# A change to a kernel

A Trainium2 kernel in Tile. Each change is traced through the code before it is run; then its result is given, and at the end why.

## The inputs

From the reference program:

~~~python
D_MODEL = 1024
BATCH = 1
SEQ = 1024
DEPTH = 1
N_META = 16
ATT_HEAD_DIM = 64
ATT_HEADS = D_MODEL // 128
ATT_WIDTH = ATT_HEADS * ATT_HEAD_DIM
Q_BLOCK = 128
SSM_WIDTH = D_MODEL // 2
SSM_GROUP_CH = 16
SSM_GROUPS = SSM_WIDTH // SSM_GROUP_CH
SSM_STATE = 64
DT_MIN = 0.001
DT_MAX = 0.1
IN_COLS = 3 * ATT_WIDTH + SSM_WIDTH + 2 * D_MODEL
MOE_GROUPS = 4
EXPERTS_PER_GROUP = 8
N_EXPERTS = MOE_GROUPS * EXPERTS_PER_GROUP
INNER_TOP_K = 2
EXPERT_FF = D_MODEL // 2
MOE_BLOCK = 128
RMS_EPS = 1e-6
NEG_BIG = -1e30
kernel_name = "hybrid_stickbreak_s5_hmoe_block"
_drawn_inputs = setup_inputs
def setup_inputs(seed: int = 0) -> dict:
    key = jax.random.key(seed)
    ks = jax.random.split(key, 32)
    nrm = jax.random.normal
    f32 = jnp.float32
    D, G, P, C, S = D_MODEL, SSM_GROUPS, SSM_STATE, SSM_GROUP_CH, SSM_WIDTH
    lam_im0 = math.pi * jnp.arange(P, dtype=f32)
    return {
        "x": nrm(ks[0], (BATCH, SEQ, D), f32),
        "meta_tokens": nrm(ks[1], (N_META, D), f32),
        "norm_mix_g": 1.0 + 0.01 * nrm(ks[2], (DEPTH, D), f32),
        "w_in": nrm(ks[3], (DEPTH, D, IN_COLS), f32) * D ** -0.5,
        "ssm_lambda_re": -0.5 + 0.01 * nrm(ks[4], (DEPTH, G, P), f32),
        "ssm_lambda_im": lam_im0 + 0.01 * nrm(ks[5], (DEPTH, G, P), f32),
        "ssm_log_dt": jax.random.uniform(ks[6], (DEPTH, G), f32, math.log(DT_MIN), math.log(DT_MAX)),
        "ssm_b_re": nrm(ks[7], (DEPTH, G, P, C), f32) * (2 * C) ** -0.5,
        "ssm_b_im": nrm(ks[8], (DEPTH, G, P, C), f32) * (2 * C) ** -0.5,
        "ssm_c_re": nrm(ks[9], (DEPTH, G, C, P), f32) * P ** -0.5,
        "ssm_c_im": nrm(ks[10], (DEPTH, G, C, P), f32) * P ** -0.5,
        "ssm_d": nrm(ks[11], (DEPTH, S), f32),
        "ssm_glu_w": nrm(ks[12], (DEPTH, S, S), f32) * S ** -0.5,
        "ssm_glu_b": 0.01 * nrm(ks[13], (DEPTH, S), f32),
        "w_branch_attn": nrm(ks[14], (DEPTH, ATT_WIDTH, D), f32) * ATT_WIDTH ** -0.5,
        "w_branch_ssm": nrm(ks[15], (DEPTH, S, D), f32) * S ** -0.5,
        "w_out": nrm(ks[16], (DEPTH, D, D), f32) * D ** -0.5,
        "norm_ffn_g": 1.0 + 0.01 * nrm(ks[17], (DEPTH, D), f32),
        "router_group_w": nrm(ks[18], (DEPTH, D, MOE_GROUPS), f32) * D ** -0.5,
        "router_group_b": 0.01 * nrm(ks[19], (DEPTH, MOE_GROUPS), f32),
        "router_expert_w": nrm(ks[20], (DEPTH, D, N_EXPERTS), f32) * D ** -0.5,
        "router_expert_b": 0.01 * nrm(ks[21], (DEPTH, N_EXPERTS), f32),
        "expert_w1": nrm(ks[22], (DEPTH, N_EXPERTS, D, EXPERT_FF), f32) * D ** -0.5,
        "expert_w3": nrm(ks[23], (DEPTH, N_EXPERTS, D, EXPERT_FF), f32) * D ** -0.5,
        "expert_w2": nrm(ks[24], (DEPTH, N_EXPERTS, EXPERT_FF, D), f32) * EXPERT_FF ** -0.5,
        "norm_final_g": 1.0 + 0.01 * nrm(ks[25], (D,), f32),
    }
def setup_inputs(seed=0):
    import zlib
    import numpy as np
    out = dict(_drawn_inputs(seed))
    spreads = {}
    factors = {'meta_tokens': 4.266,
     'norm_mix_g': 3.888,
     'ssm_lambda_re': 8.0,
     'ssm_glu_b': 7.956,
     'norm_ffn_g': 2.861,
     'router_group_b': 3.491,
     'router_expert_b': 4.307,
     'norm_final_g': 5.606}
    for name, (base, spread) in spreads.items():
        noise = np.random.default_rng([zlib.crc32(name.encode()), seed]).standard_normal(out[name].shape)
        drawn = base * np.exp(spread * noise) if base else spread * noise
        out[name] = jnp.asarray(drawn.astype(out[name].dtype))
    for name, factor in factors.items():
        out[name] = (out[name] * factor).astype(out[name].dtype)
    return out
~~~

## The kernel

This version passes the check below. Parts that the changes do not touch are left out, as marked.

~~~python
import math
from itertools import chain, islice
from contextlib import ExitStack
import numpy as np
import concourse.bass as bass
import concourse.tile as tile
from concourse import mybir
from concourse._compat import with_exitstack
from concourse.masks import make_identity
F32 = mybir.dt.float32
F32R = mybir.dt.float32r
BF = mybir.dt.bfloat16
# ... lines 13 to 15 left out
OP = mybir.AluOpType
PSUM = bass.MemoryType.PSUM
DRAM = bass.MemoryType.DRAM
D = 1024
S = 1024
NM = 16
L = S + NM
NT = S // 128
KD = D // 128
HD = 64
G = 32
CH = 16
T = 8
NCH = L // T
NE = 32
FF = 512
EPS = 1e-6
BIG = 1.0e30
RN = 12582912.0
OOB = 1 << 24
SSM_STEPS = 24
WA, WB = 20, 28
# ... lines 38 to 44 stand in the diff
CHV = ((0, 272), (272, 656), (656, 1040))
CH2 = ((NM, NM + 512), (NM + 512, L))
def _f(ap):
    return ap.bitcast(F32)
def weave(main, fill, n_main, n_fill):
    done = 0
    for k in range(n_main):
        next(main, None)
        while done * n_main < (k + 1) * n_fill:
            next(fill, None)
            done += 1
def drain(*gens):
    for g in gens:
        for _ in g:
            pass
@with_exitstack
def tile_block(ctx, tc, i, out):
    nc = tc.nc
    V, A, P = nc.vector, nc.scalar, nc.gpsimd
    def pool(c, name, bufs=1, side=None, **kw):
        return c.enter_context(tc.tile_pool(name=name, bufs=bufs, side=side, reuse_waits="tile", **kw))
    def bcast(src, n):
        return bass.AP(tensor=src.tensor, offset=src.offset, ap=[[0, 128], [1, n]])
    con = pool(ctx, "con")
    dr = pool(ctx, "dr", space=DRAM)
    ident = con.tile([128, 128], F32, name="ident")
    make_identity(nc, ident)
# ... lines 72 to 77 stand in the diff
    tab_d = dr.tile([1024, NE * 4], I32, name="tab_d")
    ye_d = dr.tile([2 * S, D], F32, name="ye_d")
    def split(h, l, src, heng=None, leng=None):
        a = (A if heng is None else heng).copy(h, src)
        return a.ins, (V if leng is None else leng).tensor_sub(l, src, _f(h)).ins
    def rstd(p, r, ss, part=None):
        n, w = ss.shape
        a = p.tile([128, w], F32, name=f"rs_a{w}")[:n]
        b = p.tile([128, w], F32, name=f"rs_b{w}")[:n]
        t = p.tile([128, w], I32, name=f"rs_t{w}")[:n]
        V.tensor_scalar(a, ss, 1.0 / D, EPS if part is None else part, op0=OP.mult, op1=OP.add)
        V.tensor_scalar(t, a.bitcast(I32), 1, None, op0=OP.logical_shift_right)
        V.tensor_scalar(r.bitcast(I32), t, -1.0, 1597463007.0, op0=OP.mult, op1=OP.add)
        V.tensor_scalar(a, a, -0.5, None, op0=OP.mult)
        for _ in range(3):
# ... lines 93 to 99 left out
    def scale(other, dst, x, r, g):
        if other:
            A.activation(dst, x, AF.Copy, scale=r)
            P.tensor_mul(dst, dst, g)
        else:
            V.scalar_tensor_tensor(dst, x, r, g, op0=OP.mult, op1=OP.mult)
    def mm3(ps, wh, wl, xh, xl, first, last):
        nc.tensor.matmul(ps, lhsT=wh, rhs=xh, start=first, stop=False)
        nc.tensor.matmul(ps, lhsT=wh, rhs=xl, start=False, stop=False)
        nc.tensor.matmul(ps, lhsT=wl, rhs=xh, start=False, stop=last)
    with ExitStack() as ca:
        ps = pool(ca, "ps", space=PSUM)
        cw = ExitStack()
        wp = pool(cw, "wp", side="right")
        def load_w(srcs, pl=wp, bufs=2):
            r = wp.tile([128, 8, 128], F32, name="wr", bufs=2)
            k0 = 0
            for s in srcs:
                n = s.shape[1]
                nc.sync.dma_start(r[:, k0:k0 + n, :], s)
                k0 += n
            h = pl.tile([128, 8, 128], F32R, name="wh", bufs=bufs)
            l = pl.tile([128, 8, 128], F32R, name="wl", bufs=bufs)
            split(h[:, :k0], l[:, :k0], r[:, :k0])
            return h, l
# ... lines 125 to 131 stand in the diff
            gp = pool(cx, "gp", bufs=2, side="right")
            def proj(col, chunks, evac):
                h, l = load_w([win[:, :, col:col + 128]])
                for n0, n1 in chunks:
                    t = ps.tile([128, 512], F32, name="mm", bufs=2)
                    for k in range(KD):
                        mm3(t[:, :n1 - n0], h[:, k, :], l[:, k, :], xh[:, k, n0:n1], xl[:, k, n0:n1], k == 0, k == KD - 1)
                    evac(t, n0, n1)
                    yield
            def gates(ms):
                for m in ms:
                    def ev_g(t, n0, n1):
                        gt = gp.tile([128, 512], F32, name="gt")
                        A.activation(gt, t, AF.Sigmoid)
                        nc.sync.dma_start(gate_d[m * 128:m * 128 + 128, n0 - NM:n1 - NM], gt)
                    yield from proj(2048 + m * 128, CH2, ev_g)
            gen = gates(range(16))
            with ExitStack() as c2:
                par = pool(c2, "par")
                with ExitStack() as c1:
                    p = pool(c1, "n1", bufs=2)
                    g = p.tile([128, D], F32, name="g", bufs=1)
                    def norms(lu, mark):
# ... lines 155 to 158 left out
                        tp = ps.tile([128, 512], F32, name="qk", bufs=2)
                        for _ in range(WA):
                            nc.tensor.matmul(tp, lhsT=z[:, :128], rhs=z, start=True, stop=True)
                        V.memset(ss, 1.0)
                        for g_, (t0, t1) in enumerate(NG):
                            xs = {}
                            for t in range(t0, t1):
                                n = 128 if t else NM
                                x = xs[t] = p.tile([128, D], F32, name="x", bufs=XB)
                                nc.sync.dma_start(x[:n], i["x"][(t - 1) * 128:t * 128, :] if t else i["meta"])
                                if t == GT:
                                    nc.sync.dma_start(g, bcast(i["norm_mix_g"], D))
                                sq = p.tile([128, D], BF, name="sq", bufs=1)
                                A.activation(sq[:n], x[:n], AF.Square, accum_out=ss[:n, t:t + 1])
                            drain(islice(lu, NL[g_]))
                            rstd(p, r[:, t0:t1], ss[:, t0:t1])
                            for t in range(t0, t1):
                                n, c0 = (128, NM + (t - 1) * 128) if t else (NM, 0)
                                xn = p.tile([128, D], F32, name="xn", bufs=2)
                                scale(NS[t], xn[:n], xs[t][:n], r[:n, t:t + 1], g[:n])
                                for hf in range(2):
                                    tp = ps.tile([128, 4, 128], F32, name="tr", bufs=3)
                                    for q in range(4):
                                        k = hf * 4 + q
                                        nc.tensor.transpose(tp[:, q, :n], xn[:n, k * 128:k * 128 + 128], ident[:n, :n])
                                    ks = slice(hf * 4, hf * 4 + 4)
                                    A.copy(xh[:, ks, c0:c0 + n], tp[:, :, :n])
                                    mark.append(V.tensor_sub(xl[:, ks, c0:c0 + n], tp[:, :, :n],
                                                             _f(xh[:, ks, c0:c0 + n])).ins)
                        yield
                    def load_u():
                        for b in range(4):
                            U.append(load_w([win[:, :, 1536 + b * 128:1664 + b * 128]], p, UB))
                            ut.append(p.tile([128, T, NCH], F32, name="ut", bufs=4))
                            yield
                    def ssm_in():
                        for n0, n1 in CHV:
                            for b in range(4):
                                t = ps.tile([128, 512], F32, name="mm", bufs=2)
                                for k in range(KD):
                                    mm3(t[:, :n1 - n0], U[b][0][:, k, :], U[b][1][:, k, :], xh[:, k, n0:n1], xl[:, k, n0:n1],
                                        k == 0, k == KD - 1)
                                A.copy(ut[b][:, :, n0 // T:n1 // T], t[:, :n1 - n0].rearrange("p (c t) -> p t c", t=T))
                                if n1 == L:
                                    nc.sync.dma_start(u_d[b * 128:b * 128 + 128], ut[b])
                                yield
# ... lines 205 to 207 left out
                    drain(norms(lu, mark))
                    sp_ = ssm_prep(tc, par, i, bcast, prep)
                    si = ssm_in()
                    for _ in range(PRE):
                        next(si)
                    with tc.issue_after(mark[-1]):
                        drain(sp_)
                    drain(si)
                with ExitStack() as c1:
                    sm = ssm(tc, pool(c1, "ssm"), ps, ident, u_d, y_d, prep)
                    weave(sm, gen, SSM_STEPS, SF)
                    drain(sm)
            P.memset(ei, OOB)
            nc.sync.dma_start(tab_d.rearrange("(a p) w -> p a w", p=128), ei[:, None, :].to_broadcast([128, 8, 128]))
# ... lines 222 to 259 stand in the diff
            M = [[mp.tile([128, 4, 512], F32R, name=n, bufs=b).rearrange("p a (b c) -> p (a b) c", b=2) for _ in range(2)]
                 for n, b in MQ]
            wop = [pool(ctx, "wo0"), None]
            wo = i["w_out"].rearrange("(k p) c -> p k c", p=128)
            W = [None, None]
            def load_wo(hf):
                W[hf] = []
                for q in range(4):
                    if hf:
                        hl = [wop[1].tile([128, 2, 512], F32R, name="w1", bufs=8) for _ in range(2)]
                    else:
                        if q % 2 == 0:
                            pg = [wop[0].tile([128, 4, 512], F32R, name="w", bufs=4) for _ in range(2)]
                        hl = [x[:, q % 2 * 2:q % 2 * 2 + 2] for x in pg]
                    W[hf] += [[x[:, k] for x in hl] for k in range(2)]
                    r = wp.tile([128, 2, 512], F32, name="wr", bufs=2)
# ... lines 276 to 306 stand in the diff
                if m >= 2:
                    next(w0, None)
            c5.close()
            wop[1] = pool(ctx, "wo1")
            drain(load_wo(1))
            cw.close()
            rp = pool(ctx, "raw", side="right")
            rt = out_proj(tc, c4, pool, ps, i, ident, M, W, h2_d, hg_d, tab_d, rstd, bcast, con, con3, ei)
    moe(tc, ctx, pool, i, ident, rt, ye_d, tab_d, h2_d, hg_d, split, con, out, rp, mp, *wop, scale)
def ssm_prep(tc, p, i, bcast, out):
    nc = tc.nc
    V, A, P = nc.vector, nc.scalar, nc.gpsimd
    def W(name, shape=(128, G), dt=F32, bufs=1):
# ... lines 320 to 324 left out
    sg, nsg = W("sgn", (128, 1)), W("nsgn", (128, 1))
    V.memset(sg[0:64], 1.0)
    V.memset(sg[64:128], -1.0)
    V.tensor_scalar(nsg, sg, -1.0, None, op0=OP.mult)
    def rnd(o, x, scale):
        V.tensor_scalar(o, x, scale, RN, op0=OP.mult, op1=OP.add)
        V.tensor_scalar(o, o, -RN, None, op0=OP.add)
    def exp(o, x):
# ... lines 333 to 340 left out
        V.tensor_scalar(a, a, 1.0, None, op0=OP.add)
        V.tensor_scalar(k, k, 127.0, 8388608.0, op0=OP.add, op1=OP.mult)
        V.tensor_copy(e, k)
        V.tensor_mul(o, a, _f(e))
    dt, th, z, mag = W("dt"), W("th"), W("z"), W("mag")
    exp(dt, ld)
    yield
# ... lines 348 to 350 left out
    yield
# ... lines 352 to 364 left out
    V.scalar_tensor_tensor(s, s, 1.0, q, op0=OP.add, op1=OP.mult)
# ... lines 366 to 368 left out
    V.tensor_scalar(c, c, 1.0, None, op0=OP.add)
# ... lines 370 to 375 left out
    yield
    Lr, Li = W("Lr", (128, T + 1, G)), W("Li", (128, T + 1, G))
# ... lines 378 to 381 left out
    BA, BB = (W(n, (128, G, CH)) for n in ("BA", "BB"))
    t1, t2 = (BB.rearrange("p g c -> p (g c)")[:, n * 4 * G:(n + 1) * 4 * G].rearrange("p (a g) -> p a g", a=4) for n in range(2))
    n = 1
    while n < T:
# ... lines 386 to 399 left out
    wr, wi, wt = W("wr"), W("wi"), W("wt")
    for _ in range(3):
        V.tensor_mul(wt, s, s)
        V.tensor_mul(wr, c, c)
        V.tensor_mul(wi, c, s)
        V.tensor_sub(c, wr, wt)
        V.tensor_scalar(s, wi, 2.0, None, op0=OP.mult)
    f1, f2 = BA[:, :, 0:8], BA[:, :, 8:16]
    def powers(nm, top, r1, i1):
        R, I = W(nm + "r", (128, G, top + 1)), W(nm + "i", (128, G, top + 1))
# ... lines 410 to 428 left out
    yield
# ... lines 430 to 448 left out
    yield
    X, X2, C1, C2, u1 = (W(n, (128, G, CH)) for n in ("X", "X2", "C1", "C2", "u1"))
    for x, x2, src in ((X, X2, i["b"]), (C1, C2, i["c"])):
        nc.sync.dma_start(x, src)
        nc.sync.dma_start(x2[0:64], src[64:128])
        nc.sync.dma_start(x2[64:128], src[0:64])
# ... lines 455 to 458 left out
    V.tensor_scalar(X2, X2, nsg, None, op0=OP.mult)
# ... lines 460 to 465 left out
    V.tensor_scalar(C1, C1, sg, None, op0=OP.mult)
    V.tensor_scalar(C2, C2, -1.0, None, op0=OP.mult)
    out.update(pa=pa, pb=pb, Lr=Lr, Li=Li, d8=d8, BA=BA, BB=BB, C1=C1, C2=C2, sg=sg, nsg=nsg, dd=dd)
def ssm(tc, p, ps, ident, u_d, y_d, prep):
    nc = tc.nc
    V, A, P = nc.vector, nc.scalar, nc.gpsimd
    pa, pb, Lr, Li, d8, BA, BB, C1, C2, sg, nsg, dd = (
        prep[n] for n in ("pa", "pb", "Lr", "Li", "d8", "BA", "BB", "C1", "C2", "sg", "nsg", "dd"))
    def W(name, shape=(128, G), dt=F32, bufs=1):
# ... lines 475 to 479 left out
    for blk in range(4):
        gs = slice(8 * blk, 8 * blk + 8)
# ... lines 482 to 488 left out
        yield
# ... lines 490 to 498 left out
        yield
        GT, tmp, ET = W("GT", (128, 8, T + 1, CH), bufs=2), W("tmp", (128, 8, T + 1, CH)), W("ET", (128, 8, T, CH))
        V.tensor_mul(GT, bj(C1, T + 1), lj(Lr, T + 1))
        V.tensor_mul(tmp, bj(C2, T + 1), lj(Li, T + 1))
        V.tensor_add(GT, GT, tmp)
        V.tensor_mul(ET, bj(BA, T), lj(Lr, T, True))
        V.tensor_mul(tmp[:, :, :T], bj(BB, T), lj(Li, T, True))
        V.tensor_add(ET, ET, tmp[:, :, :T])
        yield
        E = W("E", (128, 8, 128), bufs=2)
        for g0 in (0, 4):
            tp = ps.tile([128, 4, 128], F32, name="tr", bufs=3)
            for g in range(4):
                nc.tensor.transpose(tp[:, g], ET[:, g0 + g].rearrange("p a b -> p (a b)"), ident)
            A.copy(E[:, g0:g0 + 4], tp)
        KP = W("KP", (CH, 8, 128))
        for g0 in (0, 4):
            tp = ps.tile([128, 4, 128], F32, name="tr", bufs=3)
            for g in range(4):
                nc.tensor.matmul(tp[:CH, g], lhsT=BA[:, 8 * blk + g0 + g], rhs=GT[:, g0 + g, 0:T].rearrange("p a b -> p (a b)"),
                                 start=True, stop=True)
            A.copy(KP[:, g0:g0 + 4], tp[:CH])
        dg = W("dg", (CH, 8, CH))
        V.tensor_mul(dg, dd[:, gs, None].to_broadcast([CH, 8, CH]), ident[:CH, None, :CH].to_broadcast([CH, 8, CH]))
        V.tensor_add(KP[:, :, 0:CH], KP[:, :, 0:CH], dg)
        M = Ms[blk % 2]
        for ti in range(T):
            nc.sync.dma_start(M[ti * CH:ti * CH + CH, :, CH * ti:], KP[:, :, :128 - CH * ti])
        yield
        U = W("U", (128, 8, NCH), bufs=2)
        for ti in range(T):
            nc.sync.dma_start(U[ti * CH:ti * CH + CH],
                                bass.AP(tensor=u_d.tensor, offset=u_d.offset + blk * 128 * L + ti * NCH,
                                        ap=[[L, CH], [CH * L, 8], [1, NCH]]))
        R, m, St = W("R", (128, 8, N)), W("mm_", (128, 8, N)), W("St", (128, 8, N))
        for g0, g1 in ((0, 3), (3, 6), (6, 8)):
            bp = ps.tile([128, 3, N], F32, name="qk", bufs=2)
# ... lines 536 to 541 left out
        V.scalar_tensor_tensor(R, m, sg, R, op0=OP.mult, op1=OP.add)
        yield
# ... lines 544 to 549 left out
        V.scalar_tensor_tensor(R, m, nsg, R, op0=OP.mult, op1=OP.add)
        yield
        Y = W("Y", (128, 8, 128), bufs=1)
        for h in range(2):
            yp = ps.tile([128, 512], F32, name="qk", bufs=2).rearrange("p (a b) -> p a b", a=4)
            for g in range(4):
                gg = h * 4 + g
                nc.tensor.matmul(yp[:, g], lhsT=GT[:, gg, 1:T + 1].rearrange("p a b -> p (a b)"), rhs=R[:, gg, 1:N],
                                 start=True, stop=False)
                nc.tensor.matmul(yp[:, g], lhsT=M[:, gg], rhs=U[:, gg, 2:NCH], start=False, stop=True)
            qq = W("qq", (128, 4, 128))
            A.activation(qq, yp, AF.Square)
            V.tensor_scalar(qq, qq, 0.044715, 1.0, op0=OP.mult, op1=OP.add)
            V.tensor_mul(qq, qq, yp)
            A.activation(qq, qq, AF.Sigmoid, scale=2 * math.sqrt(2 / math.pi))
            V.tensor_mul(Y[:, h * 4:h * 4 + 4], qq, yp)
# ... lines 566 to 572 stand in the diff
    yl = p.tile([128, 4, S], F32R, name="yl", bufs=1)
    yd = y_d.rearrange("f t c -> f (t c)")
    def load(k, q):
        y = p.tile([128, 512], F32, name="y", bufs=2)
        nc.sync.dma_start(y, yd[k * 128:k * 128 + 128, q * 512:q * 512 + 512])
        return y
    for k in range(4):
        for q in range(2):
            c = slice(q * 512, q * 512 + 512)
            split(yh[:, k, c], yl[:, k, c], load(k, q))
    yield
    wg = i["glu_w"].rearrange("(k p) c -> p k c", p=128)
# ... lines 585 to 600 stand in the diff
    V, A, P = nc.vector, nc.scalar, nc.gpsimd
# ... lines 602 to 608 stand in the diff
                a, b = slice(64 * e, 64 * e + 64), slice(64 - 64 * e, 128 - 64 * e)
                A.copy(qs[e][a, m:m + n], t[a, :n])
                V.tensor_sub(qs[e][b, m:m + n], t[a, :n], _f(qs[e][a, m:m + n]))
        def ev_k(t, n0, n1):
            n = n1 - n0
            for e in range(2):
# ... lines 615 to 623 stand in the diff
            tp = ps.tile([128, 4, 2, HD], F32, name="tr", bufs=3)
            k0 = max(n0 - NM, 0) // 128
            m = (n1 - NM) // 128 - k0
            for kt in range(k0, k0 + m):
                c0 = NM + kt * 128 - n0
# ... lines 629 to 634 stand in the diff
            V.tensor_sub(Vt[:, k0:k0 + m, :, 1, :], tp[:, :m], _f(Vt[:, k0:k0 + m, :, 0, :]))
# ... lines 636 to 648 stand in the diff
                    W = NM + 128 * (qi + 1)
                    be = p.tile([128, L], F32, name="be", bufs=4)
                    pr = p.tile([128, L], F32, name="pr", bufs=2)
                    nch = (W + 511) // 512
                    step = -(-W // nch // 8) * 8
                    for c0 in range(0, W, step):
                        c1 = min(W, c0 + step)
# ... lines 656 to 666 stand in the diff
                    wts.append(be)
                yield
                po = ps.tile([128, 512], F32, name="pv", bufs=1)[:, :256]
                q1 = 2 * j + 1
                items = [(8, 2)] + [(kt, 2) for kt in range(q1)] + [(q1, 1)]
                for b0 in range(0, len(items), 2):
                    blk = items[b0:b0 + 2]
                    tp = ps.tile([128, 2, 2, 128], F32, name="tr", bufs=3)
                    wh = p.tile([128, 2, 2, 128], F32R, name="wth", bufs=3)
                    wl = p.tile([128, 2, 2, 128], F32R, name="wtl", bufs=3)
                    for s, (kt, nq) in enumerate(blk):
                        n = 128 if kt < 8 else NM
                        c0 = NM + kt * 128 if kt < 8 else 0
                        for q in range(2 - nq, 2):
                            nc.tensor.transpose(tp[:n, s, q], wts[q][:, c0:c0 + n], ident)
                    reg = [(128 if kt < 8 else NM, s, 2 - nq) for s, (kt, nq) in enumerate(blk)]
                    if len(reg) == 2 and reg[0][0] == 128 and reg[1][2] == 0:
                        reg = [(128, slice(0, 2), slice(0, 2))]
# ... lines 685 to 713 stand in the diff
    V, A, P = nc.vector, nc.scalar, nc.gpsimd
    p = pool(c4, "op", bufs=2)
    tri = con.tile([128, 128], BF, name="tri")
    ones = con.tile([128, 128], BF, name="ones")
    V.memset(ones, 1.0)
    P.affine_select(out=tri, in_=ones, pattern=[[1, 128]], base=0, channel_multiplier=-1, compare_op=OP.is_gt, fill=0.0)
    ie = con.tile([128, NE], F32, name="ie")
    P.iota(ie, pattern=[[1, NE]], base=0, channel_multiplier=0, allow_small_or_imprecise_dtypes=True)
    eg = con.tile([128, 4, 8], F32, name="eg")
    P.iota(eg, pattern=[[1, 4], [0, 8]], base=0, channel_multiplier=0, allow_small_or_imprecise_dtypes=True)
    tokf = con.tile([128, NT], F32, name="tokf")
    P.iota(tokf, pattern=[[128, NT]], base=0, channel_multiplier=1, allow_small_or_imprecise_dtypes=True)
    pay = con.tile([128, NT, 2, 4], I32, name="pay")
    P.iota(pay, pattern=[[128, NT], [0, 2], [0, 4]], base=0, channel_multiplier=1)
# ... lines 728 to 737 left out
    g2 = p.tile([128, D], F32, name="g2", bufs=1)
    nc.scalar.dma_start(g2, bcast(i["norm_ffn_g"], D))
    OH = con.tile([128, NT, NE], BF, name="OH")
    srow = _f(ei)
    P.iota(srow, pattern=[[NE, 128]], base=0, channel_multiplier=0, allow_small_or_imprecise_dtypes=True)
    num = p.tile([128, NT, 2], F32, name="num", bufs=1)
    P.iota(num[:, :, 0:1], pattern=[[0, NT], [0, 1]], base=0, channel_multiplier=1, allow_small_or_imprecise_dtypes=True)
    P.iota(num[:, :, 1:2], pattern=[[128, NT], [0, 1]], base=-2048, channel_multiplier=0, allow_small_or_imprecise_dtypes=True)
# ... lines 746 to 752 left out
    for t in range(NT):
        ts = slice(t * 128, t * 128 + 128)
        h2 = p.tile([128, D], F32, name="h2")
        hg = p.tile([128, KD, 128], F32, name="hg", bufs=1)
        xl.append(nc.sync.dma_start(h2, i["x"][ts, :]).ins)
        c = slice(t % 2 * 128, t % 2 * 128 + 128)
# ... lines 759 to 762 left out
        parts = ((0, 512), (512, 1024)) if t < NT - 1 else CL
        for n, (c0, c1) in enumerate(parts):
            cs, w, hf = slice(c0, c1), c1 - c0, c0 // 512
            wc = slice(c0 - hf * 512, c1 - hf * 512)
            o = ps.tile([128, 512], F32, name="mm", bufs=2)[:, :w]
# ... lines 768 to 775 left out
            P.tensor_mul(hg[:, :, c0 // KD:c1 // KD], *(x[:, cs].rearrange("p (q k) -> p k q", k=KD) for x in (h2, g2)))
            tp = ps.tile([128, 4, 128], F32, name="tr", bufs=3)
            hT = p.tile([128, 4, 128], F32, name="hT", bufs=2)
            for k in range(w // 128):
                nc.tensor.transpose(tp[:, k], h2[:, c0 + k * 128:c0 + k * 128 + 128], ident)
            A.copy(hT[:, :w // 128], tp[:, :w // 128])
            for k in range(w // 128):
                nc.tensor.matmul(lp[:, :36], lhsT=hT[:, k], rhs=rw[:, c0 // 128 + k], start=(c0 + k == 0), stop=(c0 + k * 128 + 128 == D))
            if c1 < D:
                V.tensor_scalar(ss[:, n:n + 1], ss[:, n:n + 1], 1.0 / D, ss[:, n - 1:n] if n else EPS, op0=OP.mult, op1=OP.add)
        rstd(p, r, ss[:, n:n + 1], ss[:, n - 1:n])
        put, hold, mm = route(nc, tc, p, ps, t, lp, r, rb, lgs[t % 2], ie, eg, tri, ones, OH, tokf, pay, tab_d, puts, srow, nb, acc, idx, rows[:, t])
# ... lines 788 to 793 left out
    lp = ps.tile([128, 512], F32, name="qk", bufs=2)
    for t in range(NT):
        nc.tensor.matmul(lp[:, :NE], lhsT=ones, rhs=OH[:, t], start=(t == 0), stop=(t == NT - 1))
    with tc.issue_after(mm):
        for _ in range(WB):
# ... lines 799 to 806 left out
        V.tensor_scalar(ov, ov, RN, None, op0=OP.add)
        V.tensor_scalar(ov, ov, -RN, 0.0, op0=OP.add, op1=OP.max)
        V.tensor_tensor_scan(cum, one, ov, 0.0, op0=OP.mult, op1=OP.add)
# ... lines 810 to 818 left out
def route(nc, tc, p, ps, t, lp, r, rb, lg, ie, eg, tri, ones, OH, tokf, pay, tab_d, puts, srow, nb, acc, idx, di):
    V, A, P = nc.vector, nc.scalar, nc.gpsimd
# ... lines 821 to 824 left out
    gl, el = lg[:, 32:40], lg[:, 0:32]
# ... lines 826 to 829 left out
    V.max(mg, gl)
    V.max_index(ng, mg, gl)
# ... lines 832 to 840 left out
    rp = ps.tile([128, 512], F32, name="qk", bufs=2)
# ... lines 842 to 844 left out
    V.tensor_scalar(c[:, 3:4], c[:, 1:2], c[:, 2:3], float(S), op0=OP.is_gt, op1=OP.mult)
    V.tensor_scalar(pay[:, t, 0, 1:2], c[:, 3:4], tokf[:, t:t + 1], None, op0=OP.add)
    V.tensor_scalar(c[:, 3:4], c[:, 3:4], -1.0, float(S), op0=OP.mult, op1=OP.add)
    V.tensor_scalar(pay[:, t, 1, 1:2], c[:, 3:4], tokf[:, t:t + 1], None, op0=OP.add)
    dl, sa, sb = w("dl", 5), w("sa", 5), w("sb", 5)
    V.tensor_scalar(dl[:, :4], gl[:, :4], mg[:, 0:1], None, op0=OP.subtract)
    V.tensor_sub(dl[:, 4:5], me[:, 1:2], me[:, 0:1])
    A.activation(sa, dl, AF.Sigmoid)
    A.activation(sb, dl, AF.Sigmoid, scale=-1.0)
# ... lines 854 to 857 left out
    for k in range(2):
        V.tensor_copy(_f(pay[:, t, k, 3:4]), r)
    V.tensor_mul(_f(pay[:, t, 0, 2:3]), sb[:, 4:5], d)
    V.tensor_mul(_f(pay[:, t, 1, 2:3]), sa[:, 4:5], d)
# ... lines 862 to 864 left out
        V.scalar_tensor_tensor(cd, pf, 0.0, oh, op0=OP.add, op1=OP.mult, accum_out=df[:, k:k + 1])
# ... lines 866 to 869 left out
    for k in range(2):
        mm = nc.tensor.matmul(rp[:, NE:NE + 1], lhsT=slot, rhs=nb[:, t, k:k + 1], start=(k == 0), stop=(k == 1)).ins
    hold = V.tensor_add(idx if t == NT - 1 else acc, rp[:, NE:NE + 1], acc).ins
    rows = tab_d.rearrange("s (e w) -> (s e) w", w=4)
    def put():
        for k in range(2):
            q = P.indirect_dma_start(out=rows, out_offset=bass.IndirectOffsetOnAxis(ap=di[:, k:k + 1], axis=0),
                                     in_=pay[:, t, k], in_offset=None)
            for other in puts:
                tc.declare_no_dep(q.ins, other, reason="every token and expert has a row of its own")
            puts.append(q.ins)
    return put, hold, mm
def moe(tc, ctx, pool, i, ident, rt, ye_d, tab_d, h2_d, hg_d, split, con, out, rp, mp, wop, wop1, scale):
    nc = tc.nc
    V, A, P = nc.vector, nc.scalar, nc.gpsimd
# ... lines 885 to 892 left out
    with ExitStack() as c:
        ps = pool(c, "psb", space=PSUM)
        p = pool(c, "ex", bufs=2)
        rowr = [wop1.tile([128, 2, 512], F32R, name="w1", bufs=8) for _ in range(8)]
        row = [_f(x).rearrange("p a b -> p (a b)") for x in rowr]
        hh, hl = (rowr[7][:, n].rearrange("p (a b) -> p a b", a=4) for n in range(2))
        xg, ss = row[:XG], p.tile([128, FF], F32, name="mid", bufs=1)
        ys = lambda e: row[XG + (e - NE + LAST) % YB]
# ... lines 901 to 904 left out
        src = []
        num = {}
        def add(key, ap, shape):
            num[key] = len(src)
            src.append((ap, shape))
        for e in range(NE + 1):
# ... lines 911 to 914 left out
            for u in range(2):
                if e:
                    add((e - 1, u, 2), w2[e - 1, :, u * 2:u * 2 + 2, :], [128, 2, D])
# ... lines 918 to 920 left out
        def page(pl, nm, b, shape, r=False):
            t = pl.tile([128, 4, FF], F32R, name=nm, bufs=b)
            return view(t if r else _f(t), shape)
# ... lines 924 to 926 left out
        def load(n):
            if n < len(src) and n not in raws:
                raws[n] = ring(n, src[n][1])
                nc.sync.dma_start(raws[n], src[n][0])
        def unit(n):
            if n not in units:
                load(n)
                pl, nm, b = (mp, "ms", 2) if len(units) % 3 == 2 else (wop, "w", 4)
# ... lines 935 to 952 left out
        def xt(e):
# ... lines 954 to 956 left out
            for q in range(2):
                tp = ps.tile([128, 4, 128], F32, name="tr", bufs=2)
# ... lines 959 to 966 left out
        parts = []
# ... lines 968 to 997 left out
        def ht():
            tp = ps.tile([128, 4, 128], F32, name="tr", bufs=2)
# ... lines 1000 to 1002 left out
        def down(e):
# ... lines 1004 to 1019 left out
            if e >= NE - LAST:
                yh, yl = last[e] = [wop1.tile([128, 2, 512], F32R, name="w1", bufs=8).rearrange("p a b -> p (a b)") for _ in range(2)]
# ... lines 1022 to 1029 left out
        def ahead(e):
            for n in range(num[e, 0, 0], len(src)):
                load(n)
        def places():
            at = ring(len(src), [128, 2, D])
# ... lines 1035 to 1054 left out
        for e in range(NE):
# ... lines 1056 to 1059 left out
            if e == NE - 1:
                ahead(e)
                hot, at = places()
                res = tiles(len(src) + 2, h2_d, 0)
            drain(g)
# ... lines 1065 to 1104 left out
        for t in range(NT):
# ... lines 1106 to 1108 left out
            with tc.issue_after(pace[t - LAG]) if t >= LAG else ExitStack():
                for n in range(2):
                    cs = slice(n * 512, n * 512 + 512)
                    nm, b = (("a1", "a3")[n], 2) if t % 3 < 2 else (f"o{n}", 1)
# ... lines 1113 to 1127 left out
def more_blocks(tc, c, pool, pe, big, ps, i, ident, rt, nov, hg_d, ye_d, tab_d):
    nc = tc.nc
    V, A, P = nc.vector, nc.scalar, nc.gpsimd
    IO = bass.IndirectOffsetOnAxis
    with ExitStack() as c:
# ... lines 1133 to 1136 left out
        P.iota(pid, pattern=[[0, 1]], base=0, channel_multiplier=1, allow_small_or_imprecise_dtypes=True)
        row = p.tile([128, 8], F32, name="row")
        P.iota(row, pattern=[[1, 8]], base=0, channel_multiplier=8, allow_small_or_imprecise_dtypes=True)
        row2 = p.tile([128, 4], F32, name="row2")
        P.iota(row2, pattern=[[1, 4]], base=0, channel_multiplier=4, allow_small_or_imprecise_dtypes=True)
        with tc.For_i(0, nov, 1):
# ... lines 1143 to 1167 left out
            for q in range(2):
                tp = ps.tile([128, 4, 128], F32, name="tr", bufs=2)
# ... lines 1170 to 1184 left out
            tp = ps.tile([128, 4, 128], F32, name="tr", bufs=2)
# ... lines 1186 to 1245 left out
~~~

## The check

Each version is built for the chip and then run in the instruction-level simulator with its race detector on. The run must end, and the outputs must be finite and agree with the reference within bounds. A version can fail by a data race, a semaphore race, a deadlock, NaN or inf, wrong values, a read of memory that it has not written, or a refusal by the build. The simulator fills memory that was never written with NaN and refuses most reads of bytes that still belong to an earlier tile. Tile gives a tile its slot at its first write; tiles of one tag take their slots in the order in which the code first writes them, while other ready work may be reordered; a deadlock over slots is found when the kernel is built.

## Change 1, to the kernel above

~~~diff
--- before.py
+++ after.py
@@ -38,7 +38,8 @@
 NS = 0, 1, 0, 0, 1, 0, 0, 1, 0
 NG, NL, GT, XB = ((0, 3), (3, 6), (6, 9)), (2, 2, 0), 2, 6
 CL = (0, 512), (512, 768), (768, 1024)
-SF, MF, GP = 21, 3, (3, 3, 2)
+SF, GP, GL = 21, (1, 3, 3), 4
+AHEAD = 2
 MQ = tuple((n, {'m': 6, 'ms': 2}[n]) for n in ('m', 'm', 'ms', 'm'))
 MR = 6
 CH3 = ((0, 352), (352, 696), (696, 1040))
@@ -72,6 +73,7 @@
     u_d = dr.tile([512, T, NCH], F32, name="u_d")
     y_d = dr.tile([512, T, 128], F32, name="y_d")
     attn_d = dr.tile([512, S], F32, name="attn_d")
+    s_d = dr.tile([512, S], F32, name="s_d")
     gate_d = dr.tile([2 * D, S], F32, name="gate_d")
     h2_d = dr.tile([S, D], F32, name="h2_d")
     hg_d = dr.tile([S, D], F32, name="hg_d")
@@ -125,7 +127,8 @@
         win = i["w_in"].rearrange("(k p) c -> p k c", p=128)
         gb = con.tile([128, 4], F32, name="glb")
         ei = con.tile([128, 128], I32, name="ei")
-        with ExitStack() as cx:
+        cx = ExitStack()
+        if True:
             xp = pool(cx, "xp", side="right")
             xh = xp.tile([128, KD, L], F32R, name="xh")
             xl = xp.tile([128, KD, L], F32R, name="xl")
@@ -222,38 +225,70 @@
             con = pool(ctx, "con2")
             c3 = ExitStack()
             ap = pool(c3, "att", bufs=2)
-            aq = [None, pool(c3, "aq1", bufs=2)]
-            cq = ExitStack()
-            aq[0] = pool(cq, "aq0", bufs=2)
+            aq = [pool(c3, "aq0", bufs=2), None]
+            cg = ExitStack()
+            nc.sync.dma_start(gb, i["glu_b"])
+            gl = glu(tc, pool(cg, "glu", bufs=2, side="right"), ps, i, load_w, mm3, split, gb, y_d, s_d)
             st = {}
-            drain(islice(gen, MF), att_proj(tc, ap, aq[0], ps, proj, ident, 0, st))
+            pr0 = att_proj(tc, ap, aq[0], ps, proj, ident, 0, st)
+            drain(islice(pr0, 4))
+            next(gl)
+            drain(pr0)
+            def ahead():
+                yield from gl
+                cg.close()
+                aq[1] = pool(c3, "aq1", bufs=2)
+                yield from att_proj(tc, ap, aq[1], ps, proj, ident, 1, st)
             for hp in range(3):
                 pair = att_pair(tc, ap, ps, ident, hp, st, attn_d)
-                fill = chain(att_proj(tc, ap, aq[(hp + 1) % 2], ps, proj, ident, hp + 1, st), islice(gen, GP[hp]))
-                weave(pair, fill, 16, 8 + GP[hp])
+                nx = ahead() if hp == 0 else att_proj(tc, ap, aq[(hp + 1) % 2], ps, proj, ident, hp + 1, st)
+                fill = chain(nx, islice(gen, GP[hp]))
+                weave(pair, fill, 16, 8 + GP[hp] + (8 if hp == 0 else 0))
                 drain(fill, pair)
             dst = []
             pair = att_pair(tc, ap, ps, ident, 3, st, attn_d, dst)
-            next(pair)
+            weave(pair, gen, 8, GL)
             drain(gen)
-            cq.close()
+            cx.close()
         with ExitStack() as c4:
             c5 = ExitStack()
             p = pool(c5, "br", side="right")
             ah, al, sh, sl = (p.tile([128, 4, S], F32R, name=n) for n in ("ah", "al", "sh", "sl"))
-            with ExitStack() as c6:
-                nc.sync.dma_start(gb, i["glu_b"])
-                at = pool(c6, "glu", bufs=2, side="right")
-                gl = glu(tc, at, ps, i, load_w, mm3, split, gb, y_d, sh, sl)
-                def loads():
-                    for k in range(3):
-                        a = wp.tile([128, 2, 512], F32, name="wr", bufs=2)
-                        nc.sync.dma_start(a, attn_d[k * 128:k * 128 + 128])
-                        split(ah[:, k], al[:, k], a.rearrange("p a b -> p (a b)"))
-                        yield
-                dst += ah, al
-                weave(pair, chain(gl, loads()), 16, 18)
-                drain(pair, gl)
+            pg = pool(c5, "gat", side="right", bufs=2)
+            wa = i["w_branch_attn"].rearrange("(k p) c -> p k c", p=128)
+            wb = i["w_branch_ssm"].rearrange("(k p) c -> p k c", p=128)
+            wu, parts = {}, {}
+            def load_s(src, h_, l_, k, n):
+                a = wp.tile([128, 2, 512], F32, name="wr", bufs=2)[:n]
+                nc.sync.dma_start(a, src[k * 128:k * 128 + n])
+                split(h_[:n, k], l_[:n, k], a.rearrange("p a b -> p (a b)"))
+            def ssm_part(m, nm):
+                wu[m] = load_w([wb[:, :, m * 128:m * 128 + 128], wa[:, :, m * 128:m * 128 + 128]])
+                h, l = wu[m]
+                for q in range(2):
+                    c = slice(q * 512, q * 512 + 512)
+                    g_ = parts[m, q] = pg.tile([128, 512], F32, name="gb", bufs=2 + 2 * AHEAD)
+                    nc.sync.dma_start(g_, gate_d[D + m * 128:D + m * 128 + 128, c])
+                    t = ps.tile([128, 512], F32, name=nm, bufs=2)
+                    for k in range(4):
+                        mm3(t, h[:, k, :], l[:, k, :], sh[:, k, c], sl[:, k, c], k == 0, k == 3)
+                    V.tensor_mul(g_, g_, t)
+                    yield
+            def early():
+                for k in range(4):
+                    load_s(s_d, sh, sl, k, 128)
+                    yield
+                for m in range(AHEAD):
+                    yield from ssm_part(m, "mm")
+                for k in range(3):
+                    load_s(attn_d, ah, al, k, 128)
+                    yield
+                load_s(attn_d, ah, al, 3, 64)
+                yield
+            dst += ah, al
+            fill = early()
+            weave(pair, fill, 8, 8 + 2 * AHEAD)
+            drain(pair, fill)
             c3.close()
             con3 = pool(ctx, "con3")
             mp = pool(ctx, "mp")
@@ -276,31 +311,20 @@
                     nc.sync.dma_start(r, wo[:, 2 * q:2 * q + 2, hf * 512:hf * 512 + 512])
                     split(*hl, r)
                     yield
-            wa = i["w_branch_attn"].rearrange("(k p) c -> p k c", p=128)
-            wb = i["w_branch_ssm"].rearrange("(k p) c -> p k c", p=128)
             w0 = load_wo(0)
-            p = pool(c5, "gat", side="right", bufs=2)
             for m in range(KD):
-                h, l = load_w([wb[:, :, m * 128:m * 128 + 128], wa[:, :, m * 128:m * 128 + 128]])
-                T2 = []
+                if m >= AHEAD:
+                    drain(ssm_part(m, "qk"))
+                h, l = wu[m]
                 for q in range(2):
                     c = slice(q * 512, q * 512 + 512)
-                    t = ps.tile([128, 512], F32, name="qk", bufs=2)
-                    for k in range(4):
-                        mm3(t, h[:, k, :], l[:, k, :], sh[:, k, c], sl[:, k, c], k == 0, k == 3)
-                    T2.append(t)
-                for q in range(2):
-                    c = slice(q * 512, q * 512 + 512)
-                    ga = p.tile([128, 512], F32, name="ga")
-                    gb = p.tile([128, 512], F32, name="gb")
-                    nc.sync.dma_start(gb, gate_d[D + m * 128:D + m * 128 + 128, c])
+                    ga, g_ = pg.tile([128, 512], F32, name="ga"), parts[m, q]
                     nc.sync.dma_start(ga, gate_d[m * 128:m * 128 + 128, c])
-                    V.tensor_mul(gb, gb, T2[q])
                     t = ps.tile([128, 512], F32, name="mm", bufs=2)
                     for k in range(4):
                         mm3(t, h[:, 4 + k, :], l[:, 4 + k, :], ah[:, k, c], al[:, k, c], k == 0, k == 3)
                     V.tensor_mul(ga, ga, t)
-                    P.tensor_add(ga, ga, gb)
+                    P.tensor_add(ga, ga, g_)
                     for r in range(2):
                         mh, ml = M[2 * q + r]
                         split(mh[:, m], ml[:, m], ga[:, r * 256:r * 256 + 256])
@@ -566,7 +590,7 @@
         for ti in range(T):
             nc.sync.dma_start(bass.AP(tensor=y_d.tensor, offset=y_d.offset + blk * 128 * S + ti * 128,
                                         ap=[[S, CH], [CH * S, 8], [1, 128]]), Y[ti * CH:ti * CH + CH])
-def glu(tc, p, ps, i, load_w, mm3, split, gb, y_d, sh, sl):
+def glu(tc, p, ps, i, load_w, mm3, split, gb, y_d, s_d):
     nc = tc.nc
     V, A, P = nc.vector, nc.scalar, nc.gpsimd
     yh = p.tile([128, 4, S], F32R, name="yh", bufs=1)
@@ -585,16 +609,16 @@
     for m in range(4):
         h, l = load_w([wg[:, :, m * 128:m * 128 + 128]])
         for q in range(2):
-            y = load(m, q)
+            y = p.tile([128, 512], F32, name="y", bufs=2).rearrange("p (t c) -> p t c", t=T)
+            nc.sync.dma_start(y, y_d[m * 128:m * 128 + 128, :, q * 64:q * 64 + 64])
             t = ps.tile([128, 512], F32, name="mm", bufs=2)
-            c = slice(q * 512, q * 512 + 512)
+            y4 = [x.rearrange("p k (t c) -> p k t c", t=T)[:, :, :, q * 64:q * 64 + 64] for x in (yh, yl)]
             for k in range(4):
-                mm3(t, h[:, k, :], l[:, k, :], yh[:, k, c], yl[:, k, c], k == 0, k == 3)
-            sg = p.tile([128, 512], F32, name="sg", bufs=1)
-            A.activation(sg, t, AF.Sigmoid, bias=gb[:, m:m + 1])
-            V.tensor_mul(sg, sg, y)
-            h_, l_ = (x[:, m].rearrange("p (c t) -> p t c", t=T)[:, q * 4:q * 4 + 4, :] for x in (sh, sl))
-            split(h_, l_, sg.rearrange("p (t c) -> p t c", t=4))
+                mm3(t, h[:, k, :], l[:, k, :], y4[0][:, k], y4[1][:, k], k == 0, k == 3)
+            sg = p.tile([128, 64, T], F32, name="sg", bufs=2)
+            A.activation(sg, t.rearrange("p (t c) -> p c t", t=T), AF.Sigmoid, bias=gb[:, m:m + 1])
+            V.tensor_mul(sg, sg, y.rearrange("p t c -> p c t"))
+            nc.sync.dma_start(s_d[m * 128:m * 128 + 128, q * 512:q * 512 + 512], sg.rearrange("p c t -> p (c t)"))
             yield
 def att_proj(tc, p, pq, ps, proj, ident, hp, st):
     nc = tc.nc
@@ -602,7 +626,7 @@
     if True:
         qs = [pq.tile([128, S], F32R, name="qs", bufs=2) for _ in range(2)]
         k1 = [pq.tile([128, L], F32R, name="kh", bufs=2) for _ in range(2)]
-        k2 = [pq.tile([128, L], F32R, name="kl", bufs=2) for _ in range(2)]
+        k2 = pq.tile([128, L], F32R, name="kl", bufs=1)
         def ev_q(t, n0, n1):
             n, m = n1 - n0, n0 - NM
             for e in range(2):
@@ -615,9 +639,10 @@
                 a, b = slice(64 * e, 64 * e + 64), slice(64 - 64 * e, 128 - 64 * e)
                 A.copy(k1[e][a, n0:n1], t[a, :n])
                 A.copy(k1[e][b, n0:n1], t[a, :n])
-                V.tensor_sub(k2[e][a, n0:n1], t[a, :n], _f(k1[e][a, n0:n1]))
-                V.tensor_sub(k2[e][b, n0:n1], t[a, :n], _f(k1[e][a, n0:n1]))
+                V.tensor_sub(k2[a, n0:n1], t[a, :n], _f(k1[e][a, n0:n1]))
         Vt = pq.tile([128, 9, 2, 2, HD], F32R, name="V", bufs=1)
+        if hp == 3:
+            Vf = _f(Vt).rearrange("p a b c d -> p (a b c d)")[:, :9 * 128].rearrange("p (a b d) -> p a b d", a=9, b=2)
         def ev_v(t, n0, n1):
             vf = p.tile([128, 384], F32, name="vf")
             A.copy(vf[:, :n1 - n0], t[:, :n1 - n0])
@@ -629,6 +654,12 @@
                 nc.tensor.transpose(tp[:, kt - k0].rearrange("p a b -> p (a b)"), vf[:, c0:c0 + 128], ident)
             if n0 == 0:
                 nc.tensor.transpose(tp[:NM, 3].rearrange("p a b -> p (a b)"), vf[:, :NM], ident)
+            if hp == 3:
+                A.copy(Vf[:, k0:k0 + m], tp[:, :m])
+                if n0 == 0:
+                    A.copy(Vf[:NM, 8:9], tp[:NM, 3:4])
+                return
+            if n0 == 0:
                 A.copy(Vt[:NM, 8:9, :, 0, :], tp[:NM, 3:4])
                 V.tensor_sub(Vt[:NM, 8:9, :, 1, :], tp[:NM, 3:4], _f(Vt[:NM, 8:9, :, 0, :]))
             A.copy(Vt[:, k0:k0 + m, :, 0, :], tp[:, :m])
@@ -636,13 +667,14 @@
         yield from proj(hp * 128, CH2, ev_q)
         yield from proj(512 + hp * 128, CH3, ev_k)
         yield from proj(1024 + hp * 128, CHV, ev_v)
-        st[hp] = qs, k1, k2, Vt
+        st[hp] = qs, k1, k2, Vf if hp == 3 else Vt
 def att_pair(tc, p, ps, ident, hp, st, attn_d, dst=None):
     nc = tc.nc
     V, A, P = nc.vector, nc.scalar, nc.gpsimd
     qs, k1, k2, Vt = st[hp]
     if True:
         for e in range(2):
+            own = slice(64 * e, 64 * e + 64)
             for j in range(4):
                 wts = []
                 for qi in (2 * j, 2 * j + 1):
@@ -656,11 +688,12 @@
                         z = ps.tile([128, 512], F32, name="qk", bufs=2)
                         q = qs[e][:, qi * 128:qi * 128 + 128]
                         nc.tensor.matmul(z[:, :c1 - c0], lhsT=q, rhs=k1[e][:, c0:c1], start=True, stop=False)
-                        nc.tensor.matmul(z[:, :c1 - c0], lhsT=q, rhs=k2[e][:, c0:c1], start=False, stop=True)
+                        nc.tensor.matmul(z[:, :c1 - c0], lhsT=q[own], rhs=k2[own, c0:c1], start=False, stop=True)
+                        A.activation(pr[:, c0:c1], z[:, :c1 - c0], AF.Sigmoid, scale=-HD ** -0.5)
                         A.activation(be[:, c0:c1], z[:, :c1 - c0], AF.Sigmoid, scale=HD ** -0.5)
-                    P.affine_select(out=be[:, W - 128:W], in_=be[:, W - 128:W], pattern=[[-1, 128]], base=0,
-                                    channel_multiplier=1, compare_op=OP.is_gt, fill=0.0)
-                    V.tensor_scalar(pr[:, :W], be[:, :W], -1.0, 1.0, op0=OP.mult, op1=OP.add)
+                    for w, fill in ((pr, 1.0), (be, 0.0)):
+                        P.affine_select(out=w[:, W - 128:W], in_=w[:, W - 128:W], pattern=[[-1, 128]], base=0,
+                                        channel_multiplier=1, compare_op=OP.is_gt, fill=fill)
                     rv = pr[:, :W][:, ::-1]
                     V.tensor_tensor_scan(rv, rv, rv, 1.0, op0=OP.mult, op1=OP.bypass)
                     P.tensor_mul(be[:, :W - 1], be[:, :W - 1], pr[:, 1:W])
@@ -685,29 +718,36 @@
                     else:
                         reg = [(n, slice(s, s + 1), slice(a, 2)) for n, s, a in reg]
                     for n, s, q in reg:
+                        if dst is not None:
+                            A.copy(_f(wh[:n, s, q]), tp[:n, s, q])
+                            continue
                         A.copy(wh[:n, s, q], tp[:n, s, q])
                         V.tensor_sub(wl[:n, s, q], tp[:n, s, q], _f(wh[:n, s, q]))
                     for s, (kt, nq) in enumerate(blk):
                         n = 128 if kt < 8 else NM
+                        if dst is not None:
+                            nc.tensor.matmul(po[:, (2 - nq) * 128:256], lhsT=Vt[:n, kt].rearrange("p a b -> p (a b)"),
+                                             rhs=_f(wh[:n, s, 2 - nq:2]).rearrange("p a b -> p (a b)"),
+                                             start=(b0 + s == 0), stop=(b0 + s == len(items) - 1), skip_group_check=True)
+                            continue
                         for r, t in enumerate((wh, wl)):
                             nc.tensor.matmul(po[:, (2 - nq) * 128:256], lhsT=Vt[:n, kt, e].rearrange("p a b -> p (a b)"),
                                              rhs=t[:n, s, 2 - nq:2].rearrange("p a b -> p (a b)"),
                                              start=(b0 + s == 0 and r == 0), stop=(b0 + s == len(items) - 1 and r == 1),
                                              skip_group_check=True)
-                c = slice(j * 256, j * 256 + 256)
-                if dst is None:
-                    ao = p.tile([64, 256], F32, name="ao")
-                    A.copy(ao, po[64:128, :])
-                    V.tensor_add(ao, po[0:64, :], ao)
-                    nc.sync.dma_start(attn_d[(2 * hp + e) * 64:(2 * hp + e) * 64 + 64, c], ao)
+                c, row = slice(j * 256, j * 256 + 256), (2 * hp + e) * 64
+                if dst:
+                    ah, al = dst
+                    A.copy(ah[own, hp, c], po[own])
+                    V.tensor_sub(al[own, hp, c], po[own], _f(ah[own, hp, c]))
                 else:
-                    ah, al = dst
-                    r, o = slice(64 * e, 64 * e + 64), slice(64 - 64 * e, 128 - 64 * e)
-                    ao = p.tile([128, 256], F32, name="ao2", bufs=1)
-                    A.copy(ao[o], po[64:128, :])
-                    V.tensor_add(ao[o], po[0:64, :], ao[o])
-                    A.copy(ah[r, hp, c], ao[o])
-                    V.tensor_sub(al[r, hp, c], ao[o], _f(ah[r, hp, c]))
+                    ao = p.tile([128, 256], F32, name="ao")[own if dst is not None else slice(0, 64)]
+                    if dst is None:
+                        A.copy(ao, po[64:128, :])
+                        V.tensor_add(ao, po[0:64, :], ao)
+                    else:
+                        A.copy(ao, po[own])
+                    nc.sync.dma_start(attn_d[row:row + 64, c], ao)
                 yield
 def out_proj(tc, c4, pool, ps, i, ident, M, W, h2_d, hg_d, tab_d, rstd, bcast, con, con3, ei):
     nc = tc.nc
~~~

### Trace

1. The diff, hunk by hunk.
 - Constants: `SF, GP, GL = 21, (1, 3, 3), 4`, `AHEAD = 2`; `MF` goes.
 - `s_d`, a DRAM tile [512, S].
 - `cx` becomes a manual stack.
 - Attention driver: `aq0` first, `glu` on the right in `cg`, `aq1` opened inside `ahead()`; then `early()` with `load_s` and `ssm_part`; `gat` moves up.
 - Branch loop: uses `wu[m]`, `parts[m, q]`; tag "gb" has 6 slots.
 - `glu`: moving operand strided, result stored to `s_d`.
 - `att_proj`: one `k2`; for hp 3 an fp32 `Vf`.
 - `att_pair`: K=64 second matmul, `pr` by its own Sigmoid, fp32 path for hp 3, new output stores.

2. Generator counts. `gates` yields 16 × 2 = 32. Consumed: 21 + (1+3+3) + 4 = 32, and `drain(gen)` follows anyway. `att_proj` yields 2+3+3 = 8. `gl` yields 1 + 8; `next(gl)` takes one, so `ahead()` gives 8 + 8, and with `GP[0]` = 1 the fill is 17 = `8 + 1 + 8`. `drain(fill, pair)` ends `att_proj`, which sets `st[1]` before the next pair reads it. `early()` yields 4 + 4 + 3 + 1 = 12 = `8 + 2 * AHEAD`. These agree.

3. Does the `dst` switch fall between the heads? `att_pair` yields twice per j, so 8 per head. `weave(pair, gen, 8, GL)` stops at the j=3 closing yield of e=0. Until then `dst` is `[]`: not None, yet false, so `A.copy(ao, po[own])` and a store to `attn_d` rows 384 to 447. After `dst += ah, al`, e=1 writes `ah[own, hp, c]` with rows 64:128, hp=3. `load_s(attn_d, ah, al, 3, 64)` fills rows 0:64 of the same column block. All 128 rows of blocks 0..3 get written; `attn_d` and `s_d` are tiles of `dr`, tracked like the others.

4. Pool stacks. Right: wp, xp, gp, glu; `cg.close()` drops glu while it is on top. Left: ap, aq0, then aq1, with nothing opened between. `cx.close()` closes gp then xp, after `drain(gen)`, the last reader of `xh`. br and gat follow on the right; c3 closes on the left, later c5 on the right. The order holds.

5. Space, bytes per partition. wp 6 × 4096 = 24576; xp 2 × 33280 = 66560; gp 4096; glu 32768 + 8192 = 40960. ap: vf 3072, be 16640, pr 8320, wth and wtl 12288, ao 2048, total 42368. aq: qs 8192, kh 8320, kl 4160, V 9216, total 29888.
 - Glu phase: 24576+66560+4096+40960+42368+29888 = 208448.
 - Tail of attention: wp 24576, br 65536, gat 4096+12288, ap 42368, two aq 59776: 208640.
 The Trainium skill's SBUF page gives about 208 KiB usable. That leaves about 4,200. Printed constants: ident 512, ei 512, glb 32 (padded), and con2's tri, ones, ie, eg, tokf, pay, OH at 1568: 2624. So about 1,600 remain for unprinted constants in con and con2. Those are left out; the printed lines fit.
 - Branch loop: right 106496, mp 65536, wo0 32768: 204800 plus 2624 leaves about 5,400 for the unprinted constants and for con3, whose tiles are not printed.

6. Slots. "wh" and "wl" have 2: `wu[0]` and `wu[1]` hold both until the loop. m=2 loads a third only after m=0's reads, which come earlier in the code; no other `load_w` lies between. "gb": 4 held by m=0,1, then 2 for m=2, and m=3 reuses m=0's. "wr" rotates in code order among `load_s`, `load_w` and `load_wo`. `wl` ("wtl") of hp 3 is never written, hence takes no slot. In "mm", `ssm_part` evacuates each tile by `V.tensor_mul(g_, g_, t)` before the next in its chain. PSUM tags tr 3, mm 2, qk 2, pv 1 still make 8 banks. No cycle appears.

7. Scores. `k2[a, n0:n1]` for e=0 fills rows 0:64, for e=1 rows 64:128. `qs[e][own]` holds the high part of q, the other half the low part. First matmul: (qh + ql)·kh; second, K=64: qh·kl. The dropped product is ql·kl, as in `mm3`. Both operands start at partition 64e, a legal row position. Could different row tiles hit one bank together? The second matmul follows a 128-row matmul to that bank, and the bank's next user also starts with a 128-row `start=True` matmul after ScalarE has read it. So, since ScalarE's read comes between, two disjoint row tiles never write one bank unordered.

8. `pr`. sigmoid(-z) equals 1 − sigmoid(z). The chunks cover 0..W; `affine_select` fills 1.0 in `pr` and 0.0 in `be` under the same mask as before, so masked places give the old 1 − 0 = 1. Both are SBUF tiles, legal for GpSimd. The scan reads `pr[:, :W]`, all written.

9. hp 3 values. `Vf` is [128, 9, 2, 64] over the first 1152 words of the tile's 2304. Chunks (0,272), (272,656), (656,1040) give k0 = 0, 2, 5 and m = 2, 3, 3: blocks 0..7. Block 8 has rows 0:16, read only with n=16. The lhsT columns are (head, d), so head e lies in `po[own]`; the other half is finite and unused. `wh` is written and read as fp32 through `_f`, so the operand dtypes match. The first item (8, 2) starts all 256 columns, and only one group lives in the bank.

10. `glu`. `yh` columns are (t, c) with c of 128; the q half takes c in q·64..+64, giving [128, 8, 64], 512 columns. `y` reads the same t and c. `t.rearrange("p (t c) -> p c t", t=T)` puts the result into `sg` as [c, t]; stored column q·512 + c·8 + t is token (q·64 + c)·8 + t, the same token order the old split into `sh` produced. The output has one free dim and the moving operand two; the counts match and three-dim patterns are encodable, but the Trainium skill does not say whether the builder compares dims. For fp32 PSUM reads, the strided ScalarE read is element aligned. `gb` is loaded before `glu` runs.

11. Branch loop. `h[:, k]` is wb, `h[:, 4 + k]` is wa, as `load_w` orders them. `parts[m, q]` is gate times the SSM part, and `ga` adds the attention part. The same sum as before. Gate rows D + m·128 are complete, since `drain(gen)` precedes `early()`.

12. Weighing: no ordering, value or slot fault was found. The riskiest new access is the split of `ah` block 3 between `load_s` and the direct e=1 write; `weave(pair, gen, 8, GL)` closes it. What remains open is the tight SBUF total with some constants unprinted, and the strided moving operand in the builder. A pass is expected.

Verdict before the run: it passes the check (chance of passing: 77 in 100).

### Result

The version passed the check. It also gave the right result on a Trainium2 chip.

## Why change 1 passed

A near version produced NaN or inf:

~~~text
NonfiniteError: attn_d_67 has 16384 nan elements, 25%
~~~

From that version to this one:

~~~diff
--- before.py
+++ after.py
@@ -248,5 +248,5 @@
             dst = []
             pair = att_pair(tc, ap, ps, ident, 3, st, attn_d, dst)
-            weave(pair, gen, 7, GL)
+            weave(pair, gen, 8, GL)
             drain(gen)
             cx.close()
@@ -288,5 +288,5 @@
             dst += ah, al
             fill = early()
-            weave(pair, fill, 9, 8 + 2 * AHEAD)
+            weave(pair, fill, 8, 8 + 2 * AHEAD)
             drain(pair, fill)
             c3.close()
~~~

The easiest place to break is the moment `dst` stops being empty. `att_pair` yields twice per j, so `weave(pair, gen, 8, GL)` stops at the closing yield of j=3 for e=0. All four column blocks of head 6 have then gone to `attn_d` rows 384 to 447, because `if dst:` is false on `[]`. Only then does `dst += ah, al` run. Head 7 goes straight into `ah`/`al` rows 64:128, and `load_s(attn_d, ah, al, 3, 64)` fetches head 6.

The near version's 7 stops at the mid yield of j=3, before that block's output. On resuming, `dst` is filled, so `A.copy(ah[own, hp, c], po[own])` takes columns 768 to 1023 of head 6, and `attn_d` never receives them. `load_s` then reads 64 × 256 = 16384 unwritten elements, 25% of its 64 × 1024 read. The message gives exactly that count, share and tensor.

The rule comes from the code: a list tested at each output switches the destination for every later block, so it must be filled between heads. The 9 to 8 in the second weave only matches the pair's remaining yields; `drain(pair, fill)` would finish either count.

The trace in hindsight. Step 3 decided it: "`weave(pair, gen, 8, GL)` stops at the j=3 closing yield of e=0", counted as 8 yields per head, which is the very count the near version misses. The result settles the open doubts of steps 5 and 10: the pools fit although some constants are unprinted, and the builder accepts the two-free-dim moving operand in `glu`. Step 5's remaining room rested on left-out tiles.

To carry over. When a change lets a shared list switch a generator's output destination midway, count the yields to the switch and check that each block sent to the old destination is written before the later load reads it.
